# Attention layer: softmax buffer packing for short query blocks, deferred transposes, earlier weight preparation and a rescheduled closing phase

A Trainium2 kernel in Tile, reviewed for correctness before it was run.

## The reference

~~~python
import math
import jax, jax.numpy as jnp
from jax import lax
import numpy as np
D_MODEL = 1024
BATCH = 1
SEQ = 1024
DEPTH = 2
N_MIXERS = 2
N_CONV_LAYERS = (DEPTH + 1) // 2
N_ATTN_LAYERS = DEPTH // 2
WIDTH = D_MODEL
N_PROJ = 4
CONV_K = 3
N_DIFF_HEADS = 8
HEAD_DIM = 64
V_DIM = 2 * HEAD_DIM
N_MAPS = 2 * N_DIFF_HEADS
NUM_BUCKETS = 32
MAX_EXACT = NUM_BUCKETS // 2
REL_MAX_DIST = 128
Q_BLOCK = 128
RMS_EPS = 1e-6
kernel_name = "hybrid_shortconv_diffattn_trunk"
def rmsnorm(x, g):
    xf = x.astype(jnp.float32)
    y = xf * lax.rsqrt(jnp.mean(xf * xf, axis=-1, keepdims=True) + RMS_EPS)
    return (y * g.astype(jnp.float32)).astype(x.dtype)
def t5_causal_bucket(dist):
    d_safe = jnp.maximum(dist, 1).astype(jnp.float32)
    large = MAX_EXACT + (jnp.log(d_safe / MAX_EXACT) / math.log(REL_MAX_DIST / MAX_EXACT)
                         * (NUM_BUCKETS - MAX_EXACT)).astype(jnp.int32)
    large = jnp.minimum(large, NUM_BUCKETS - 1)
    return jnp.where(dist < MAX_EXACT, dist, large)
def lambda_init_for(layer_idx):
    return 0.8 - 0.6 * math.exp(-0.3 * layer_idx)
def short_conv_mixer(h, w_in, w_out, conv_w):
    s = h.shape[1]
    proj = h @ w_in
    b_gate, c_gate, u, z = jnp.split(proj, N_PROJ, axis=-1)
    v = c_gate * u
    vp = jnp.pad(v, ((0, 0), (CONV_K - 1, 0), (0, 0)))
    conv = (vp[:, 0:s] * conv_w[:, 0] + vp[:, 1:s + 1] * conv_w[:, 1]
            + vp[:, 2:s + 2] * conv_w[:, 2])
    y = b_gate * conv * jax.nn.silu(z)
    return y @ w_out
def diff_attn_mixer(h, w_in, w_out, lq1, lk1, lq2, lk2, subln_g, bias_dist, lambda_init):
    bsz, s = h.shape[0], h.shape[1]
    proj = h @ w_in
    q, k, v, z = jnp.split(proj, N_PROJ, axis=-1)
    q = q.reshape(bsz, s, N_MAPS, HEAD_DIM)
    k = k.reshape(bsz, s, N_MAPS, HEAD_DIM)
    v = v.reshape(bsz, s, N_DIFF_HEADS, V_DIM)
    lam = (jnp.exp(jnp.sum(lq1.astype(jnp.float32) * lk1.astype(jnp.float32)))
           - jnp.exp(jnp.sum(lq2.astype(jnp.float32) * lk2.astype(jnp.float32)))
           + lambda_init)
    scale = HEAD_DIM ** -0.5
    n_blk = s // Q_BLOCK
    q_blocks = q.reshape(bsz, n_blk, Q_BLOCK, N_MAPS, HEAD_DIM).transpose(1, 0, 2, 3, 4)
    k_pos = jnp.arange(s, dtype=jnp.int32)
    def block(args):
        q_blk, blk_idx = args
        q_pos = blk_idx * Q_BLOCK + jnp.arange(Q_BLOCK, dtype=jnp.int32)
        logits = jnp.einsum('bqhd,bkhd->bhqk', q_blk, k,
                            preferred_element_type=jnp.float32) * scale
        dist = q_pos[:, None] - k_pos[None, :]
        bias = bias_dist[:, jnp.maximum(dist, 0)].astype(jnp.float32)
        logits = jnp.where(dist[None, None] >= 0, logits + bias[None], -jnp.inf)
        p = jax.nn.softmax(logits, axis=-1).reshape(bsz, N_DIFF_HEADS, 2, Q_BLOCK, s)
        a = p[:, :, 0] - lam * p[:, :, 1]
        o = jnp.einsum('bhqk,bkhe->bqhe', a.astype(v.dtype), v)
        return rmsnorm(o, subln_g) * (1.0 - lambda_init)
    o = lax.map(block, (q_blocks, jnp.arange(n_blk, dtype=jnp.int32)))
    o = o.transpose(1, 0, 2, 3, 4).reshape(bsz, s, N_DIFF_HEADS * V_DIM)
    return (o * jax.nn.silu(z)) @ w_out
def setup_inputs(seed: int = 0) -> dict:
    key = jax.random.key(seed)
    ks = jax.random.split(key, 13)
    f32 = jnp.float32
    x = jax.random.normal(ks[0], (BATCH, SEQ, D_MODEL), f32)
    norm_g = 1.0 + 0.02 * jax.random.normal(ks[1], (DEPTH, D_MODEL), f32)
    w_in = jax.random.normal(ks[2], (DEPTH, D_MODEL, N_PROJ * WIDTH), f32) * D_MODEL ** -0.5
    w_out = jax.random.normal(ks[3], (DEPTH, WIDTH, D_MODEL), f32) * WIDTH ** -0.5
    conv_w = jax.random.normal(ks[4], (N_CONV_LAYERS, WIDTH, CONV_K), f32) * CONV_K ** -0.5
    lambda_q1 = 0.1 * jax.random.normal(ks[5], (N_ATTN_LAYERS, HEAD_DIM), f32)
    lambda_k1 = 0.1 * jax.random.normal(ks[6], (N_ATTN_LAYERS, HEAD_DIM), f32)
    lambda_q2 = 0.1 * jax.random.normal(ks[7], (N_ATTN_LAYERS, HEAD_DIM), f32)
    lambda_k2 = 0.1 * jax.random.normal(ks[8], (N_ATTN_LAYERS, HEAD_DIM), f32)
    subln_g = 1.0 + 0.02 * jax.random.normal(ks[9], (N_ATTN_LAYERS, V_DIM), f32)
    rel_bias = 0.5 * jax.random.normal(ks[10], (NUM_BUCKETS, N_MAPS), f32)
    final_g = 1.0 + 0.02 * jax.random.normal(ks[11], (D_MODEL,), f32)
    return {"x": x, "norm_g": norm_g, "w_in": w_in, "w_out": w_out, "conv_w": conv_w,
            "lambda_q1": lambda_q1, "lambda_k1": lambda_k1, "lambda_q2": lambda_q2,
            "lambda_k2": lambda_k2, "subln_g": subln_g, "rel_bias": rel_bias,
            "final_g": final_g}
def reference(x, norm_g, w_in, w_out, conv_w, lambda_q1, lambda_k1, lambda_q2, lambda_k2,
              subln_g, rel_bias, final_g):
    s = x.shape[1]
    bias_dist = rel_bias[t5_causal_bucket(jnp.arange(s, dtype=jnp.int32))].T
    for i in range(DEPTH):
        h = rmsnorm(x, norm_g[i])
        j = i // N_MIXERS
        if i % N_MIXERS == 0:
            out = short_conv_mixer(h, w_in[i], w_out[i], conv_w[j])
        else:
            out = diff_attn_mixer(h, w_in[i], w_out[i], lambda_q1[j], lambda_k1[j],
                                  lambda_q2[j], lambda_k2[j], subln_g[j], bias_dist,
                                  lambda_init_for(i))
        x = x + out
    return rmsnorm(x, final_g)
_drawn_inputs = setup_inputs
def setup_inputs(seed=0):
    import zlib
    import numpy as np
    out = dict(_drawn_inputs(seed))
    spreads = {}
    factors = {'lambda_q1': 64.0,
     'lambda_q2': 3.051,
     'lambda_k2': 4.731,
     'subln_g': 21.768,
     'final_g': 8.003}
    for name, (base, spread) in spreads.items():
        noise = np.random.default_rng([zlib.crc32(name.encode()), seed]).standard_normal(out[name].shape)
        drawn = base * np.exp(spread * noise) if base else spread * noise
        out[name] = __import__('jax').numpy.asarray(drawn.astype(out[name].dtype))
    for name, factor in factors.items():
        out[name] = (out[name] * factor).astype(out[name].dtype)
    return out
~~~

## The kernel before

This version passed the check below.

Parts that the change does not touch are left out, as marked.

~~~python
import math
from contextlib import ExitStack
import numpy as np
import concourse.bass as bass
import concourse.tile as tile
from concourse import mybir
from concourse._compat import with_exitstack
from concourse.masks import make_identity
F32 = mybir.dt.float32
F32R = mybir.dt.float32r
F16 = mybir.dt.float16
BF16 = mybir.dt.bfloat16
I32 = mybir.dt.int32
AF = mybir.ActivationFunctionType
ALU = mybir.AluOpType
AX = mybir.AxisListType.X
PSUM = bass.MemoryType.PSUM
DRAM = bass.MemoryType.DRAM
P = 128
D = 1024
S = 1024
KC = D // P
NH = 8
HD = 64
NMAPS = 16
NBUCK = 32
EPS = 1e-6
LAM_INIT = 0.8 - 0.6 * math.exp(-0.3)
MASK = -3.0e38
STRIP = 384
class Ring:
    def __init__(self, pool, tags):
        self.pool, self.tags, self.n = pool, tags, 0
    def tile(self, shape, dtype, name):
# ... lines 35 to 37 left out
        return pool.tile(shape, dtype, tag=tag, name=name)
@with_exitstack
def trunk(ctx: ExitStack, tc: tile.TileContext, a: dict, out: bass.AP):
    nc = tc.nc
    V, A, G, T = nc.vector, nc.scalar, nc.gpsimd, nc.tensor
# ... lines 43 to 45 left out
    const = ctx.enter_context(tc.tile_pool(name="const", bufs=1))
    xp = ctx.enter_context(tc.tile_pool(name="xp", bufs=KC))
    wp = ctx.enter_context(tc.tile_pool(name="wp", bufs=1))
    sl = ctx.enter_context(tc.tile_pool(name="sl", bufs=1))
    sm = ctx.enter_context(tc.tile_pool(name="sm", bufs=1))
    dram = ctx.enter_context(tc.tile_pool(name="dram", bufs=1, space=DRAM))
    psm = ctx.enter_context(tc.tile_pool(name="psm", bufs=3, space=PSUM))
    pss = ctx.enter_context(tc.tile_pool(name="pss", bufs=2, space=PSUM))
    psa = ctx.enter_context(tc.tile_pool(name="psa", bufs=1, space=PSUM))
    WARM = 10
# ... lines 56 to 61 left out
    g_sb = const.tile([P, 2, KC], F32, name="g_sb")
    dma(out=g_sb, in_=a["norm_g"])
    ident = const.tile([P, P], F32, name="ident")
    ones_r = const.tile([P, P], F32R, name="ones_r")
    ones = f(ones_r)
    ones16 = const.tile([P, 1], BF16, name="ones16")
    neghalf = const.tile([P, KC], F32, name="neghalf")
    cw = const.tile([P, KC, 3], F32, name="cw")
    fg = const.tile([P, KC], F32, name="fg")
    gsub = const.tile([P, 1], F32, name="gsub")
    rcol = const.tile([P, KC], F32, name="rcol")
    r_bc = const.tile([P, S], F32, name="r_bc")
# ... lines 74 to 84 left out
    zero = sl.tile([P, 512], F16, tag=free[0], name="zero")
    V.memset(zero, 0.0)
    warm = psa.tile([P, 512], F32, tag="av", name="warm")
    for i in range(WARM):
        T.matmul(warm, lhsT=zero[:, :P], rhs=zero, start=True, stop=True)
    def unit(src, dst=None, raw=None, gain=None):
        wr = r_wr.tile([P, D], F32, name="wr") if raw is None else raw
        dma(out=wr, in_=src)
        wh, wl = dst or [wp.tile([P, D], F32R, tag=t, bufs=2, name=t) for t in ("wh", "wl")]
# ... lines 94 to 108 left out
    HALF = (slice(0, 512), slice(512, 1024))
    FULL = ((0, 0, 512), (512, 512, 512))
    def new_x():
        xh = [xp.tile([P, S], F32R, tag="xh", name=f"xh{k}") for k in range(KC)]
        xl = [xp.tile([P, S], F32R, tag="xl", name=f"xl{k}") for k in range(KC)]
# ... lines 114 to 120 left out
    def col_sums(parts, n):
        cps = psa.tile([P, 512], F32, tag="av", name="cps")
# ... lines 123 to 128 left out
    def norm_cols(sqs, n, rdst, tmp=None):
# ... lines 130 to 134 left out
        ms = const.tile([P, KC], F32, tag="ms", bufs=1, name="ms")
        V.tensor_scalar(out=ms[:, :n], in0=cps, scalar1=1.0 / D, scalar2=EPS, op0=ALU.mult, op1=ALU.add)
        G.tensor_tensor(out=rdst, in0=ms[:, :n], in1=neghalf[:, :n], op=ALU.pow)
    def spread(r, tiles, eng):
        n = r.shape[-1]
        rh = const.tile([P, 2, 4], F32R, tag="rh", bufs=2, name="rh")
# ... lines 141 to 146 left out
    def rows(tiles, n, at=None):
        pool, tag = at or (psa, "av")
        bps = pool.tile([P, 512], F32, tag=tag, name="bps")
# ... lines 150 to 152 left out
    def norm_rows(rsrc, dst, n, tags, at=None):
        for b0 in range(0, n, 4):
            nb = min(4, n - b0)
            dgs = sl.tile([P, 2, nb, P], F32R, tag=tags[b0 // 4 % len(tags)], name="dg")
# ... lines 157 to 162 left out
    x2d = dram.tile([KC, P, S], F32, name="x2d")
    rrd = dram.tile([NH, 2, 512], F32, name="rrd")
    yd = dram.tile([NH, 2, P, 512], F32, name="yd")
    stripd = dram.tile([NMAPS, STRIP], F32, name="stripd")
# ... lines 167 to 169 left out
    w3 = [(sl.tile([P, D], F32R, tag=y_tags[7 + 3 * u], name="w3h"),
           sl.tile([P, D], F32R, tag=y_tags[8 + 3 * u], name="w3l"),
           sl.tile([P, D], F32, tag=y_tags[9 + 3 * u], name="w3r")) for u in range(3)]
    ps3 = [[(pss.tile([P, 1024], F32, tag="sc", name="big"), FULL)],
           [(pss.tile([P, 1024], F32, tag="sc", name="big"), FULL)],
           [(psm.tile([P, 512], F32, tag="mm", name="mm"), ((0, 0, 512),)),
            (psm.tile([P, 512], F32, tag="mm", name="mm"), ((0, 512, 512),))]]
    acc = sl.tile([P, S], F32, tag=t_acc, name="acc")
# ... lines 178 to 180 left out
    def load_x(k):
        xrs[k] = r_xr.tile([P, S], F32, name="xr")
        for s in pieces(k):
            dma(out=xrs[k][:, s], in_=a["xT"][k][:, s])
    def split_x(k):
# ... lines 186 to 193 left out
        sq = sl.tile([P, S], F32, tag=t_sq, name="sq")
        A.activation(out=sq, in_=xr, func=AF.Square)
        G.tensor_tensor(out=acc, in0=acc, in1=sq, op=ALU.add)
    for k2 in range(0, KC, 2):
        s2 = slice(k2 * P, (k2 + 2) * P)
        for u, (wh, wl, wr) in enumerate(w3):
            dma(out=wr[:, s2], in_=a["w_in0"][u][:, s2])
            if u == 0:
                load_x(k2)
        load_x(k2 + 1)
        for u, (wh, wl, wr) in enumerate(w3):
            A.activation(out=wh[:, s2], in_=wr[:, s2], func=AF.Copy)
            G.tensor_tensor(out=wl[:, s2], in0=wr[:, s2], in1=f(wh)[:, s2], op=ALU.subtract)
        for k in (k2, k2 + 1):
            split_x(k)
# ... lines 209 to 213 left out
    with tc.high_priority(offset=100):
        norm_cols([acc], KC, rcol, (r_xr.tile([P, S], F32, name="r1"), r_xr.tile([P, S], BF16, name="r2")))
        norm_rows(rcol, r_bc, KC, [t_acc, t_xr[0]])
    r2 = sl.tile([P, S], F32, tag=t_r2, name="r2")
    V.tensor_tensor(out=r2, in0=r_bc, in1=r_bc, op=ALU.mult)
    yh = [sl.tile([P, S], F32R, tag=y_tags[2 * k], name=f"yh{k}") for k in range(KC)]
    yl = [sl.tile([P, S], F32R, tag=y_tags[2 * k + 1], name=f"yl{k}") for k in range(KC)]
    for c in range(KC):
        ps = {}
        for gi, gname in enumerate("cuzb"):
            if c == 0 and gi < 3:
                ps[gname] = [pt[:, o:o + 512] for pt, rng in ps3[gi] for o, _, _ in rng]
            else:
                wh, wl = unit(a["w_in0"][4 * c + gi])
                pt = pss.tile([P, 1024], F32, tag="sc", name="big")
                mm3(pt, wh, wl, xh, xl, FULL)
                ps[gname] = [pt[:, s] for s in HALF]
            if gname == "c":
                crs = []
                for i, s in enumerate(HALF):
                    cr = sm.tile([P, 512], F32, tag="hi", bufs=2, name="cr")
                    if c == 0:
                        A.activation(out=cr, in_=ps["c"][i], func=AF.Copy)
                    else:
                        V.tensor_tensor(out=cr, in0=ps["c"][i], in1=r2[:, s], op=ALU.mult)
                    crs.append(cr)
            elif gname == "u":
                v = sl.tile([P, S], F32, tag=t_v, name="v")
                for i, s in enumerate(HALF):
                    V.tensor_tensor(out=v[:, s], in0=ps["u"][i], in1=crs[i], op=ALU.mult)
                if c == 0:
                    V.tensor_tensor(out=v, in0=v, in1=r2, op=ALU.mult)
                t = r_t.tile([P, S], F32, name="t")
# ... lines 247 to 250 left out
            elif gname == "z":
                zs = []
                for i, s in enumerate(HALF):
                    zr = sm.tile([P, 512], F32, tag="lo", bufs=2, name="zr")
                    V.tensor_tensor(out=zr, in0=ps["z"][i], in1=r_bc[:, s], op=ALU.mult)
                    th = sm.tile([P, 512], F32, tag=("dgh", "dgl")[i], name="th")
                    A.activation(out=th, in_=zr, func=AF.Tanh, scale=0.5)
                    V.scalar_tensor_tensor(out=th, in0=th, scalar=1.0, in1=zr, op0=ALU.add, op1=ALU.mult)
                    G.tensor_tensor(out=th, in0=th, in1=r_bc[:, s], op=ALU.mult)
                    zs.append(th)
                for i, s in enumerate(HALF):
                    G.tensor_tensor(out=t[:, s], in0=t[:, s], in1=zs[i], op=ALU.mult)
            else:
                for i, s in enumerate(HALF):
                    V.tensor_tensor(out=t[:, s], in0=ps["b"][i], in1=t[:, s], op=ALU.mult)
                A.activation(out=yh[c], in_=t, func=AF.Copy)
                V.tensor_tensor(out=yl[c], in0=t, in1=f(yh[c]), op=ALU.subtract)
    rb = sl.tile([NBUCK, NMAPS], F32, tag=t_r2, name="rb")
    dma(out=rb, in_=a["rel_bias"])
    oh = sl.tile([NBUCK, 256], F32, tag=t_sq, name="oh")
    dma(out=oh, in_=a["onehot"])
    bias_ps = psa.tile([P, 512], F32, tag="av", name="bias_ps")
    T.matmul(bias_ps[:NMAPS, :256], lhsT=rb, rhs=oh, start=True, stop=True)
    strip = sl.tile([NMAPS, STRIP], F32, tag=t_v, name="strip")
    V.memset(strip[:, :P - 1], MASK)
    V.tensor_copy(out=strip[:, P - 1:P + 255], in_=bias_ps[:NMAPS, :256])
    V.memset(strip[:, P + 255:], 0.0)
    dma(out=stripd, in_=strip)
    lq = sl.tile([P, 4, HD], F32, tag=t_r2, name="lq")
    dma(out=lq, in_=a["lam"].unsqueeze(0).partition_broadcast(P))
    lp = sl.tile([P, 2, HD], F32, tag=t_v, name="lp")
    V.tensor_tensor(out=lp, in0=lq[:, 0:4:2, :], in1=lq[:, 1:4:2, :], op=ALU.mult)
    ls = const.tile([P, 2], F32, name="ls")
    V.reduce_sum(out=ls, in_=lp, axis=AX)
    le = const.tile([P, 2], F32, name="le")
    A.activation(out=le, in_=ls, func=AF.Exp)
    lam = const.tile([P, 1], F32, name="lam")
    V.tensor_tensor(out=lam, in0=le[:, 0:1], in1=le[:, 1:2], op=ALU.subtract)
    V.tensor_scalar(out=lam, in0=lam, scalar1=LAM_INIT, scalar2=None, op0=ALU.add)
    lab = const.tile([P, 1], F32, name="lab")
    V.scalar_tensor_tensor(out=lab, in0=lam, scalar=-1.0, in1=lam, op0=ALU.mult, op1=ALU.max)
    V.tensor_scalar(out=lab, in0=lab, scalar1=1.0, scalar2=None, op0=ALU.add)
    V.reciprocal(out=lab, in_=lab)
    cc = const.tile([P, 1], F32, name="cc")
    V.tensor_scalar(out=cc, in0=lab, scalar1=2.0 ** 14, scalar2=None, op0=ALU.mult)
    nlam = const.tile([P, 1], F32, name="nlam")
    V.tensor_scalar(out=nlam, in0=lam, scalar1=-1.0, scalar2=None, op0=ALU.mult)
    ec2 = const.tile([P, 1], F32, name="ec2")
    V.tensor_scalar(out=ec2, in0=cc, scalar1=cc, scalar2=EPS, op0=ALU.mult, op1=ALU.mult)
    V.tensor_scalar(out=ec2, in0=ec2, scalar1=1e-37, scalar2=None, op0=ALU.max)
    xh, xl = new_x()
    r_x2 = Ring(sl, [t_t[0], t_v])
    acc = sl.tile([P, S], F32, tag=t_acc, name="acc")
    for d in range(KC):
        wh, wl = unit(a["w_out0"][d])
        xr = r_xr.tile([P, S], F32, name="xr")
        dma(out=xr, in_=a["xT"][d])
        pt = pss.tile([P, 1024], F32, tag="sc", name="big")
        mm3(pt, wh, wl, yh, yl, FULL)
        x2 = r_x2.tile([P, S], F32, name="x2")
        V.tensor_tensor(out=x2, in0=pt, in1=xr, op=ALU.add)
        A.activation(out=xh[d], in_=x2, func=AF.Copy, scale=g_sb[:, 1, d:d + 1])
        V.scalar_tensor_tensor(out=xl[d], in0=x2, scalar=g_sb[:, 1, d:d + 1], in1=f(xh[d]),
                               op0=ALU.mult, op1=ALU.subtract)
        dma(out=x2d[d], in_=x2)
        if d == 0:
            A.activation(out=acc, in_=x2, func=AF.Square)
        else:
            sq = sl.tile([P, S], F32, tag=t_sq, name="sq")
# ... lines 320 to 322 left out
    def input_norm(between):
        norm_cols([acc, sq], KC, rcol, (r_xr.tile([P, S], F32, name="r1"), r_xr.tile([P, S], BF16, name="r2")))
        between()
        norm_rows(rcol, r_bc, KC, [t_acc, t_xr[0]], (pss, "sc"))
    heads = [dict() for _ in range(NH)]
    L7 = NH - 1
    NS = 8 * NH
    own = (slice(0, HD), slice(HD, P))
    r_wr.tags.append("wr1")
    class Unit:
        def __init__(self, src):
            self.src = src
        def load(self):
            self.wr = r_wr.tile([P, D], F32, name="wr")
            dma(out=self.wr, in_=self.src)
        def prep(self):
            self.wh, self.wl = (wp.tile([P, D], F32R, tag=t, bufs=2, name=t) for t in ("wh", "wl"))
            A.activation(out=self.wh, in_=self.wr, func=AF.Copy)
            G.tensor_tensor(out=self.wl, in0=self.wr, in1=f(self.wh), op=ALU.subtract)
    class Half:
        def __init__(self, unit, half):
            self.unit, self.half, self.s = unit, half, HALF[half]
        def mm(self, at=None):
            pool, tag = at or (psm, "mm")
            self.pt = pool.tile([P, 512], F32, tag=tag, name="mm")
            mm3(self.pt, self.unit.wh, self.unit.wl, xh, xl, ((0, self.s.start, 512),))
# ... lines 349 to 351 left out
    class Key(Half):
# ... lines 353 to 355 left out
        def low(self, m, eng):
            kt = heads[self.h]["k"][m]
            eng.tensor_tensor(out=self.lo[own[m]], in0=self.tq[own[m]], in1=f(kt)[own[m], self.s], op=ALU.subtract)
            dma(out=f(kt)[own[1 - m], self.s], in_=f(self.lo)[own[m]])
        def first(self):
            if not self.half:
                heads[self.h]["k"] = [r_k.tile([P, S], F32R, name="kt") for m in range(2)]
            self.tq = sm.tile([P, 512], F32, tag="hi", bufs=2, name="tq")
            V.scalar_tensor_tensor(out=self.tq, in0=self.pt, scalar=HD ** -0.5, in1=r_bc[:, self.s],
                                   op0=ALU.mult, op1=ALU.mult)
            self.lo = sm.tile([P, 512], F32R, tag="lo", bufs=2, name="lo")
# ... lines 367 to 371 left out
    class Query(Half):
# ... lines 373 to 375 left out
        def first(self):
            tq = sm.tile([P, 512], F32, tag="hi", bufs=2, name="tq")
            V.tensor_tensor(out=tq, in0=self.pt, in1=r_bc[:, self.s], op=ALU.mult)
            tiles = heads[self.h].setdefault("q", {})
            for m in range(2):
                qt = tiles[m, self.half] = r_q.tile([P, 2, 512], F32R, name="qt")
                A.activation(out=qt[own[m], 0, :], in_=tq[own[m]], func=AF.Copy)
                G.tensor_tensor(out=qt[own[m], 1, :], in0=tq[own[m]], in1=f(qt)[own[m], 0, :], op=ALU.subtract)
                dma(out=f(qt)[own[1 - m], ::-1, :], in_=f(qt)[own[m]])
    class Gate(Half):
        def __init__(self, unit, half, h):
            super().__init__(unit, half)
            self.h = h
        def first(self):
            self.zr = sm.tile([P, 512], F32, tag="hi", bufs=2, name="zr")
            V.tensor_tensor(out=self.zr, in0=self.pt, in1=r_bc[:, self.s], op=ALU.mult)
            if self.h == L7:
                if not self.half:
                    sz7.append(r_k.tile([P, S], F32, name="sz7"))
                self.th = sz7[0][:, self.s]
            else:
                self.th = sm.tile([P, 512], F32, tag="tq", name="th")
            A.activation(out=self.th, in_=self.zr, func=AF.Tanh, scale=0.5)
        def third(self):
            V.scalar_tensor_tensor(out=self.th, in0=self.th, scalar=1.0, in1=self.zr, op0=ALU.add, op1=ALU.mult)
            if self.h < L7:
                self.multiply()
        def multiply(self):
            o = heads[self.h]["o"][:, self.s]
            for factor in (rbs.pop((self.h, self.half)), self.th):
                G.tensor_tensor(out=o, in0=o, in1=factor, op=ALU.mult)
            if self.h < L7 - 1:
                dma(out=yd[self.h, self.half], in_=o)
    sz7, rbs = [], {}
    class Values:
        def __init__(self, units, j, part):
            self.units, self.j, self.part, self.n = units, j, part, 0
            self.tps = (2 * part, 2 * part + 1)
        def mm(self):
            u = self.n
            if u == 0:
                self.pts = {tp: psm.tile([P, 2, 256], F32, tag="mm", name="mm") for tp in self.tps}
                if not self.part:
                    vh, vl = (r_v.tile([P, KC, 256], F16, name="vt") for part in range(2))
                    us = sm.tile([P, 2], F32, tag="us", bufs=2, name="us")
                    for h in (2 * self.j, 2 * self.j + 1):
                        heads[h]["v"] = vh, vl, us
            wh, wl = self.units[u].wh, self.units[u].wl
            for tp in self.tps:
                for i in range(2):
                    ts = slice((2 * tp + i) * P, (2 * tp + i + 1) * P)
                    for k in range(4 * u, 4 * u + 4):
                        kk = slice((k % 4) * 256, (k % 4 + 1) * 256)
                        for x, w in ((xh, wh), (xh, wl), (xl, wh)):
                            T.matmul(self.pts[tp][:, i, :], lhsT=x[k][:, ts], rhs=w[:, kk],
                                     start=(k == 0 and i == 0 and x is xh and w is wh),
                                     stop=(k == KC - 1 and x is xl), skip_group_check=True)
            self.n += 1
        def squares(self, u):
            sqs = []
            if u == 0:
                self.aux = sm.tile([P, 2, 256], F32, tag="aux", name="aux")
            for k in range(4 * u, 4 * u + 4):
                if k % 2 == 0:
                    sqs.append(sm.tile([P, 2, 256], F32, tag="lo", bufs=2, name="sqs"))
                A.activation(out=sqs[-1][:, k % 2, :], in_=f(self.units[u].wh)[:, (k % 4) * 256:(k % 4 + 1) * 256],
                             func=AF.Square, scale=g_sb[:, 1, k:k + 1])
            self.sqs = sqs
        def sums(self, u):
# ... lines 445 to 447 left out
            else:
                V.tensor_tensor(out=a_, in0=a_, in1=b_, op=ALU.add)
                V.tensor_tensor(out=self.aux, in0=self.aux, in1=a_, op=ALU.add)
                self.sq = sm.tile([P, 256], F32R, tag="sqw", name="sq")
                V.tensor_tensor(out=self.sq, in0=self.aux[:, 0, :], in1=self.aux[:, 1, :], op=ALU.add)
        def bound(self):
            nps = psa.tile([P, 512], F32, tag="av", name="nps")
            T.matmul(nps[:, :256], lhsT=ones_r, rhs=self.sq, start=True, stop=True)
            half = self.aux[:, 0, :].bitcast(I32)
            srow = self.aux[:, 1, :]
# ... lines 458 to 465 left out
        def second(self):
            if self.n < 2:
                return
            if not self.part:
                self.bound()
                heads[2 * self.j]["srow"] = self.aux[:, 1, :]
            vh, vl, us = heads[2 * self.j]["v"]
            srow = heads[2 * self.j]["srow"]
            for tp in self.tps:
                pt = self.pts[tp]
                bs = slice(2 * tp, 2 * tp + 2)
                tv = sm.tile([P, 2, 256], F32, tag="hi", bufs=2, name="tv")
# ... lines 478 to 480 left out
                A.activation(out=vh[:, bs, :], in_=tv, func=AF.Copy)
                G.tensor_tensor(out=vl[:, bs, :], in0=tv, in1=vh[:, bs, :], op=ALU.subtract)
            if not self.part:
                V.reduce_sum(out=us, in_=self.sd, axis=AX)
                V.reciprocal(out=us, in_=us)
        third = first
    evict = []
    def scores(h, qb):
        hd = heads[h]
        L = (qb + 1) * P
        n = max(256, L)
        st = sm.tile([P, 2], F32, tag="st", bufs=4, name="st")
        p1_ = r_p1.tile([P, S], F32, name="p1")
        p2_ = r_p2.tile([P, S], F32, name="p2")
        near = slice(max(0, L - 256), L)
        nw = min(256, L)
        off = 128 if qb == 4 else 0
        for maps in ((0, 1),) if n <= 512 else ((0,), (1,)):
            sc = pss.tile([P, len(maps), 1024 // len(maps)], F32, tag="sc", name="sc")[:, :, off:]
            for i, m in enumerate(maps):
                qt = hd["q"][m, qb // 4]
                kt = hd["k"][m]
                ts = slice((qb % 4) * P, (qb % 4 + 1) * P)
                cuts = sorted({0, min(n, 512 - off), n})
                for c0, c1_ in zip(cuts, cuts[1:]):
# ... lines 506 to 508 left out
            ms = slice(maps[0], maps[-1] + 1)
            V.tensor_tensor(out=sc[:, :, near], in0=sc[:, :, near], in1=hd["bias"][:, ms, nw - 1::-1], op=ALU.add)
            nm = sm.tile([P, 2], F32, tag="nm", bufs=4, name="nm")
            V.tensor_reduce(out=nm[:, ms], in_=sc[:, :, :L], axis=AX, op=ALU.max, negate=True)
            for i, m in enumerate(maps):
                A.activation(out=(p1_, p2_)[m][:, :L], in_=sc[:, i, :L], func=AF.Exp, bias=nm[:, m:m + 1],
                             accum_out=st[:, m:m + 1])
        hd["p", qb] = p1_, p2_, st
    def differences(h, qb):
        hd = heads[h]
        L = (qb + 1) * P
        p1_, p2_, st = hd.pop(("p", qb))
        cs = sm.tile([P, 2], F32, tag="cs", bufs=2, name="cs")
        V.reciprocal(out=cs, in_=st)
        V.tensor_scalar(out=cs[:, 1:2], in0=cs[:, 1:2], scalar1=st[:, 0:1], scalar2=nlam, op0=ALU.mult, op1=ALU.mult)
        V.tensor_scalar(out=cs[:, 0:1], in0=cs[:, 0:1], scalar1=cc, scalar2=None, op0=ALU.mult)
        V.scalar_tensor_tensor(out=p1_[:, :L], in0=p2_[:, :L], scalar=cs[:, 1:2], in1=p1_[:, :L],
                               op0=ALU.mult, op1=ALU.add)
        p16 = p2_.bitcast(F16)
        ah, al = p16[:, :L], p16[:, L:2 * L]
        if qb >= 5:
            A.activation(out=p1_[:, :L], in_=p1_[:, :L], func=AF.Copy, scale=cs[:, 0:1])
            A.activation(out=ah, in_=p1_[:, :L], func=AF.Copy)
            G.tensor_tensor(out=al, in0=p1_[:, :L], in1=ah, op=ALU.subtract)
        else:
            A.activation(out=ah, in_=p1_[:, :L], func=AF.Copy, scale=cs[:, 0:1])
            V.scalar_tensor_tensor(out=al, in0=p1_[:, :L], scalar=cs[:, 0:1], in1=ah, op0=ALU.mult, op1=ALU.subtract)
        at = p1_.bitcast(F16).rearrange("p (b q) -> p b q", q=P)
        dma(out=at[:, :2 * qb + 2, :], in_=p16[:, :2 * L], transpose=True)
        hd["at", qb] = at
    def values(h, g):
        hd = heads[h]
        es = slice((h % 2) * P, (h % 2 + 1) * P)
        vh, vl, us = hd["v"]
        av = psa.tile([P, 512], F32, tag="av", name="av")
        for qi in range(2):
            qb = 2 * g + qi
            at = hd["at", qb]
            for kb in range(qb + 1):
                for v, r in ((vh, kb), (vh, qb + 1 + kb), (vl, kb)):
                    T.matmul(av[:, qi * P:(qi + 1) * P], lhsT=v[:, kb, es], rhs=at[:, r, :],
                             start=(kb == 0 and r == 0 and v is vh), stop=(kb == qb and v is vl))
        if "o" not in hd:
            hd["o"] = r_z.tile([P, S], F32, name="o")
        evict.append(lambda: V.tensor_scalar(out=hd["o"][:, g * 256:(g + 1) * 256], in0=av[:, :256], scalar1=us[:, h % 2:h % 2 + 1],
                                             scalar2=None, op0=ALU.mult))
    def head_squares(h, half):
        sq = sm.tile([P, 512], F32, tag="dgh", name="sqo")
        A.activation(out=sq, in_=heads[h]["o"][:, HALF[half]], func=AF.Square)
        return sq
    def head_sums(h, half, sq):
        cps = col_sums([sq], 4)
        def rest():
            rr = sm.tile([P, 4], F32, tag="rr", bufs=2, name="rr")
            V.tensor_scalar(out=rr, in0=cps, scalar1=1.0 / P, scalar2=ec2, op0=ALU.mult, op1=ALU.add)
            G.tensor_tensor(out=rr, in0=rr, in1=neghalf[:, 0:4], op=ALU.pow)
            return rr
        evict.append(lambda: rrs.append((h, half, rest())))
    rrs, last_squares = [], []
    def store_factors():
        while rrs and rrs[0][0] < L7:
            h, half, rr = rrs.pop()
            with nc.allow_non_contiguous_dma(reason="512 single elements"):
                dma(out=rrd[h, half].rearrange("(b p) -> p b", p=P), in_=rr)
    def fetch_factors(h, half):
        rbs[h, half] = rb = sm.tile([P, 512], F32, tag="dgl", name="rb")
        dma(out=rb, in_=rrd[h, half].unsqueeze(0).partition_broadcast(P))
    def bias_of(h):
        heads[h]["bias"] = bias = sm.tile([P, 2, 256], F32, tag="bias", bufs=2, name="bias")
        src = stripd[2 * h:2 * h + 1, :]
        dma(out=bias, in_=bass.AP(src.tensor, src.offset, [[1, P], [STRIP, 2], [1, 256]]))
    plan, units = {}, []
    def unit_of(src, step):
        units.append([step, step, Unit(src)])
        return units[-1]
    def add(kind, h, steps):
        cls, base = {"k": (Key, NH), "q": (Query, 0), "z": (Gate, 2 * NH)}[kind]
        u = unit_of(a["w_in1"][base + h], steps[0])
        u[1] = steps[1]
        for half, step in enumerate(steps):
            plan[step] = cls(u[2], half, h)
    def add_v(j, part, steps):
# ... lines 591 to 598 left out
    for h in range(1, NH):
        s0 = 8 * h + 2
        if h < L7:
            add_v((h + 1) // 2, (h + 1) % 2, (s0, s0 + 1))
            add("k", h + 1, (s0 + 2, s0 + 4))
            add("q", h + 1, (s0 + 3, s0 + 5))
            add("z", h - 1, (s0 + 6, s0 + 7))
        else:
            add("z", L7, (s0, s0 + 1))
            add("z", h - 1, (s0 + 2, s0 + 3))
    units.sort(key=lambda x: x[0])
    loads, preps, when = {}, {}, {}
    for i, (_, _, u) in enumerate(units):
        when[i] = max(units[i - 2][1] + 1, when[i - 1], -1) if i > 1 else -9
        preps.setdefault(when[i], []).append(u)
        loads.setdefault(max(when[i - 2] + 1, -1) if i > 1 else -9, []).append(u)
    fetches = {}
    for t, half in plan.items():
        if isinstance(half, Gate) and half.h < L7:
            fetches.setdefault(t - 1 + half.half, []).append((half.h, half.half))
    def step(s, score=True):
        h, qb = divmod(s, 8)
        for u in loads.get(s, ()):
            u.load()
        todo, evict[:] = evict[:], []
        for fn in todo:
            fn()
        last = plan.get(s - 1)
        sqo = None
        if s % 4 == 3 and 0 <= s - 7:
            ph, pqb = divmod(s - 7, 8)
            sqo = ph, pqb // 4, head_squares(ph, pqb // 4)
        if last:
            last.first()
        half = plan.get(s)
        bounds = isinstance(half, Values) and not half.part
        if bounds:
            half.squares(int(half is last))
        if score:
            scores(h, qb)
        if bounds:
            half.sums(int(half is last))
        for u in preps.get(s, ()) if s else ():
            u.prep()
        if isinstance(last, Values) and last is not half:
            last.second()
        if half and s:
            half.mm()
        if last and not isinstance(last, Values):
            last.second()
        if 0 <= s - 1 < NS - 1:
# ... lines 650 to 653 left out
        ph, pqb = divmod(s - 4, 8)
        if s % 2 == 0 and 0 <= s - 4 < NS:
            values(ph, pqb // 2)
        if sqo and s < NS - 1:
            head_sums(*sqo)
        elif sqo:
            last_squares[:] = sqo
        if qb == 6 and h < L7 and score:
            bias_of(h + 1)
        for what in fetches.get(s, ()):
            fetch_factors(*what)
    def prelude():
        for u in loads[-9]:
            u.load()
        units[0][2].prep()
        units[1][2].prep()
        for u in loads[-1]:
            u.load()
        for s in (-4, -3, -2):
            plan[s].mm()
        def between():
            for u in preps[-1]:
                u.prep()
            plan[-1].mm((pss, "sc"))
        input_norm(between)
# ... lines 679 to 683 left out
        bias_of(0)
        for u in preps[0]:
            u.prep()
        plan[0].mm()
    yh, yl = [], []
    def split_y(h, half, yr):
        s = HALF[half]
        A.activation(out=yh[h][:, s], in_=yr, func=AF.Copy)
        V.tensor_tensor(out=yl[h][:, s], in0=yr, in1=f(yh[h])[:, s], op=ALU.subtract)
    raw_y = {}
    def fetch_y(h, half):
        raw_y[h, half] = yr = r_raw[0].tile([P, 2, 512], F32, name="yr")
        for i in range(2):
            dma(out=yr[:, i, :], in_=yd[h + i, half])
    def splits(h, half):
        yr = raw_y.pop((h, half))
# ... lines 700 to 702 left out
    def fetch_w(d):
        raw_w[d] = r_raw[0].tile([P, D], F32, name="wr")
        dma(out=raw_w[d], in_=a["w_out1"][d])
    def prep_w(d):
        wr = raw_w.pop(d)
        if d < 2:
            wh, wl = (wp.tile([P, D], F32R, tag=t, bufs=2, name=t) for t in ("wh", "wl"))
        else:
            wh, wl = (sl.tile([P, D], F32R, tag=t, name="wo") for t in wtags[d])
        A.activation(out=wr, in_=wr, func=AF.Copy, scale=gsub)
        A.activation(out=wh, in_=wr, func=AF.Copy)
        V.tensor_tensor(out=wl, in0=wr, in1=f(wh), op=ALU.subtract)
        wo[d] = wh, wl
    residuals, wanted = [], []
    def fetch_residual(d, t0, n):
        xr = sm.tile([P, n], F32, tag=("hi", "lo")[d % 2], bufs=2, name="xr")
        dma(out=xr, in_=x2d[d][:, t0:t0 + n])
        residuals.append(xr)
    def out_take(d, pt, t0, n, x3s, accs):
        xr = residuals.pop(0)
# ... lines 723 to 726 left out
        if not accs:
            acc = sm.tile([P, n], F32, tag="tq", name="acc") if n == 512 else sm.tile([P, n], F32, tag="bias", bufs=2, name="acc")
            accs.append(acc)
            A.activation(out=acc, in_=x3, func=AF.Square)
        else:
            sq = sm.tile([P, n], F32, tag="aux", name="sq")
            A.activation(out=sq, in_=x3, func=AF.Square)
            if d < KC - 1:
                G.tensor_tensor(out=accs[0], in0=accs[0], in1=sq, op=ALU.add)
            else:
                accs.append(sq)
        A.activation(out=x3, in_=x3, func=AF.Copy, scale=fg[:, d:d + 1])
    def finish(t0, n, x3s, accs):
        nb = n // P
        end = t0 + n == S
        rc = const.tile([P, 4], F32, tag="rc", bufs=2, name="rc")
        tmp = None if end else (sm.tile([P, n], F32, tag="dgl", name="r1"), sm.tile([P, n], BF16, tag="sqw", name="r2"))
        norm_cols(accs, nb, rc[:, :nb], tmp)
        yield
        rt = None if end else r_bc[:, t0:t0 + n]
        rps = norm_rows(rc, rt, nb, r_z.tags[1:])
        yield
        eng, r = (V, rps[:, :n]) if end else (G, rt)
        for d in range(0, KC, 2):
            pair = x3s[d // 2]
            eng.tensor_tensor(out=pair, in0=pair, in1=r.unsqueeze(1).to_broadcast([P, 2, n]), op=ALU.mult)
            if not end:
                yield
            dma(out=out[d:d + 2, :, t0:t0 + n].rearrange("d p t -> p d t"), in_=pair)
        yield
    def x3_tiles(tags, n):
        tiles = [sl.tile([P, 1024 // n, n], F32, tag=tag, name="x3") for tag in tags]
# ... lines 759 to 761 left out
    def last_factors(half, tag):
        (_, _, rr), = rrs
        rrs.clear()
        dg = sl.tile([P, 2, 4, P], F32R, tag=tag, name="dg")
        dgs = dg[:, 0], dg[:, 1]
        spread(rr, dgs, V)
        def rest(bps):
            o7 = heads[L7]["o"][:, HALF[half]]
            for i, dg in enumerate(dgs):
                T.matmul(bps, lhsT=ones_r, rhs=dg.rearrange("p a b -> p (a b)"), start=(i == 0), stop=(i == 1))
            V.tensor_tensor(out=o7, in0=bps, in1=o7, op=ALU.mult)
            split_y(L7, half, o7)
        return rest
    def gate_last(half):
        o7 = heads[L7]["o"][:, HALF[half]]
        V.tensor_tensor(out=o7, in0=o7, in1=sz7[0][:, HALF[half]], op=ALU.mult)
    wo, wtags, r_raw = {}, {}, []
    pts = {}
    def layer1():
        prelude()
        for s in range(NS):
            step(s)
            if s >= 56:
                closing(s)
        tail()
    def closing(s):
        if s == 56:
            n = r_q.n
            q0, q1, q2, q3, spare = (r_q.tags[(n + 1 + i) % 5] for i in range(5))
            r_raw.append(Ring(sl, [spare, (wp, "wr0"), (wp, "wr1")]))
            pb = [r_p2.tags[(r_p2.n + i) % 3] for i in (1, 2, 0)]
            wtags.update({2: r_v.tags[:2], 3: (q0, q1), 4: (r_k.tags[1], pb[0]), 5: (q2, q3), 6: r_k.tags[2:],
                          7: (pb[1], pb[2])})
            fetch_w(2)
        elif s == 57:
            prep_w(2)
        elif s == 59:
            fetch_w(3)
            fetch_w(0)
        elif s == 60:
            prep_w(3)
            prep_w(0)
        elif s == 61:
            yh[:], yl[:] = new_x()
            fetch_y(0, 0)
            fetch_y(2, 0)
        elif s == 62:
            splits(0, 0)
            fetch_w(1)
            fetch_y(4, 0)
        elif s == 63:
            splits(2, 0)
            differences(L7, 7)
            for d in (0, 2, 3):
                pts[d] = psm.tile([P, 512], F32, tag="mm", name="mm")
                part(pts[d], d, 0, 512, (0, 1))
            for t0, n in ((0, 512), (512, 256), (768, 256)):
                order = (0, 2, 3, 1, 4, 5, 6, 7) if not t0 else range(KC)
                wanted.extend((d, t0, n) for d in order)
    def tail():
# ... lines 822 to 825 left out
        step(NS, False)
        rest = last_factors(0, r_p1.tags[4])
        splits(4, 0)
        split_y(L7 - 1, 0, heads[L7 - 1]["o"][:, HALF[0]])
        prep_w(1)
        fetch_w(4)
        fetch_w(5)
        for i in range(3):
            fetch_residual(*wanted.pop(0))
        for d in (0, 2, 3):
            part(pts[d], d, 0, 512, (4, 5, 6))
        pts[1] = pss.tile([P, 512], F32, tag="sc", name="big")
        part(pts[1], 1, 0, 512, range(7))
        step(NS + 1, False)
        rest(psa.tile([P, 512], F32, tag="av", name="bps"))
        prep_w(4)
        prep_w(5)
        fetch_w(6)
        fetch_w(7)
        pts[4] = pss.tile([P, 512], F32, tag="sc", name="big")
        part(pts[4], 4, 0, 512, range(7))
        step(NS + 2, False)
        step(NS + 3, False)
        x3a = x3_tiles([r_p1.tags[4], r_p1.tags[0], r_p1.tags[1], r_z.tags[0]], 512)
        accs = []
        for d in (0, 2, 3, 1, 4):
            part(pts[d], d, 0, 512, (7,))
            out_take(d, pts[d], 0, 512, x3a, accs)
        fetch_y(0, 1)
        prep_w(6)
        prep_w(7)
        fetch_y(2, 1)
        fetch_y(4, 1)
        pts[5] = psm.tile([P, 512], F32, tag="mm", name="mm")
        part(pts[5], 5, 0, 512, range(KC))
        head_sums(*last_squares)
        step(NS + 4, False)
        gate_last(1)
        rest = last_factors(1, r_v.tags[2])
        split_y(L7 - 1, 1, heads[L7 - 1]["o"][:, HALF[1]])
        out_take(5, pts[5], 0, 512, x3a, accs)
        splits(0, 1)
        pt = psm.tile([P, 512], F32, tag="mm", name="mm")
        part(pt, 6, 0, 512, range(KC))
        rest(psa.tile([P, 512], F32, tag="av", name="bps"))
# ... lines 871 to 873 left out
        pt = psm.tile([P, 512], F32, tag="mm", name="mm")
# ... lines 875 to 877 left out
        for t0, tags in ((512, r_v.tags[2:]), (768, r_p1.tags[2:4])):
            x3b = x3_tiles(tags, 256)
            accs = []
            for d in range(KC):
                pt = psm.tile([P, 512], F32, tag="mm", name="mm")
# ... lines 883 to 921 left out
def kernel(**inputs):
# ... lines 923 to 926 left out
    for name, arr in _layout(inputs).items():
        arrays[f"in_{name}"] = arr
        aps[name] = nc.dram_tensor(f"in_{name}", arr.shape, mybir.dt.from_np(arr.dtype), kind="ExternalInput").ap()
    out = nc.dram_tensor("out_T", (KC, P, S), F32, kind="ExternalOutput").ap()
    with tile.TileContext(nc, schedule_with_timeline_sim=True) as tc:
        trunk(tc, aps, out)
    r = run(nc, [arrays], core_ids=[0])
# ... lines 934 to 936 left out
~~~

## The change

For the first four query blocks of a head, the two softmax maps now share one 4 KiB tile. This frees slots in the second probability ring, and for most heads the per-head normalisation factors are broadcast into those slots. The low-part subtraction and DMA transpose of the long blocks move to the next step, so that they stay out of the way of more urgent work. Weight splits needed one step later are prepared at the start of the step, and the raw loads follow them. In the last eight steps, the fetches are issued before each step's work and the splits stay after it.

~~~diff
--- before.py
+++ after.py
@@ -489,10 +489,14 @@
         hd = heads[h]
         L = (qb + 1) * P
         n = max(256, L)
         st = sm.tile([P, 2], F32, tag="st", bufs=4, name="st")
-        p1_ = r_p1.tile([P, S], F32, name="p1")
-        p2_ = r_p2.tile([P, S], F32, name="p2")
+        if qb < 4:
+            p12 = r_p1.tile([P, 2, 512], F32, name="p1")
+            p1_, p2_ = p12[:, 0, :], p12[:, 1, :]
+        else:
+            p1_ = r_p1.tile([P, S], F32, name="p1")
+            p2_ = r_p2.tile([P, S], F32, name="p2")
         near = slice(max(0, L - 256), L)
         nw = min(256, L)
         off = 128 if qb == 4 else 0
         for maps in ((0, 1),) if n <= 512 else ((0,), (1,)):
@@ -513,8 +517,9 @@
             for i, m in enumerate(maps):
                 A.activation(out=(p1_, p2_)[m][:, :L], in_=sc[:, i, :L], func=AF.Exp, bias=nm[:, m:m + 1],
                              accum_out=st[:, m:m + 1])
         hd["p", qb] = p1_, p2_, st
+    turns = []
     def differences(h, qb):
         hd = heads[h]
         L = (qb + 1) * P
         p1_, p2_, st = hd.pop(("p", qb))
@@ -528,15 +533,21 @@
         ah, al = p16[:, :L], p16[:, L:2 * L]
         if qb >= 5:
             A.activation(out=p1_[:, :L], in_=p1_[:, :L], func=AF.Copy, scale=cs[:, 0:1])
             A.activation(out=ah, in_=p1_[:, :L], func=AF.Copy)
-            G.tensor_tensor(out=al, in0=p1_[:, :L], in1=ah, op=ALU.subtract)
         else:
             A.activation(out=ah, in_=p1_[:, :L], func=AF.Copy, scale=cs[:, 0:1])
             V.scalar_tensor_tensor(out=al, in0=p1_[:, :L], scalar=cs[:, 0:1], in1=ah, op0=ALU.mult, op1=ALU.subtract)
-        at = p1_.bitcast(F16).rearrange("p (b q) -> p b q", q=P)
-        dma(out=at[:, :2 * qb + 2, :], in_=p16[:, :2 * L], transpose=True)
-        hd["at", qb] = at
+        def turn():
+            if qb >= 5:
+                G.tensor_tensor(out=al, in0=p1_[:, :L], in1=ah, op=ALU.subtract)
+            at = p1_.bitcast(F16).rearrange("p (b q) -> p b q", q=P)
+            dma(out=at[:, :2 * qb + 2, :], in_=p16[:, :2 * L], transpose=True)
+            hd["at", qb] = at
+        if qb < 5 or h == L7:
+            turn()
+        else:
+            turns.append(turn)
     def values(h, g):
         hd = heads[h]
         es = slice((h % 2) * P, (h % 2 + 1) * P)
         vh, vl, us = hd["v"]
@@ -569,10 +580,18 @@
         while rrs and rrs[0][0] < L7:
             h, half, rr = rrs.pop()
             with nc.allow_non_contiguous_dma(reason="512 single elements"):
                 dma(out=rrd[h, half].rearrange("(b p) -> p b", p=P), in_=rr)
+    rb2 = []
     def fetch_factors(h, half):
-        rbs[h, half] = rb = sm.tile([P, 512], F32, tag="dgl", name="rb")
+        if h == L7 - 1:
+            rb = sm.tile([P, 512], F32, tag="dgl", name="rb")
+        elif half:
+            rb = rb2[0][:, 1, :]
+        else:
+            rb2[:] = [r_p2.tile([P, 2, 512], F32, name="rb")]
+            rb = rb2[0][:, 0, :]
+        rbs[h, half] = rb
         dma(out=rb, in_=rrd[h, half].unsqueeze(0).partition_broadcast(P))
     def bias_of(h):
         heads[h]["bias"] = bias = sm.tile([P, 2, 256], F32, tag="bias", bufs=2, name="bias")
         src = stripd[2 * h:2 * h + 1, :]
@@ -606,31 +625,39 @@
         else:
             add("z", L7, (s0, s0 + 1))
             add("z", h - 1, (s0 + 2, s0 + 3))
     units.sort(key=lambda x: x[0])
-    loads, preps, when = {}, {}, {}
-    for i, (_, _, u) in enumerate(units):
+    loads, preps, early, when, soon = {}, {}, {}, {}, {}
+    for i, (use, _, u) in enumerate(units):
         when[i] = max(units[i - 2][1] + 1, when[i - 1], -1) if i > 1 else -9
-        preps.setdefault(when[i], []).append(u)
-        loads.setdefault(max(when[i - 2] + 1, -1) if i > 1 else -9, []).append(u)
+        soon[i] = when[i] > 0 and use == when[i] + 1
+        (early if soon[i] else preps).setdefault(when[i], []).append(u)
+        loads.setdefault(max(when[i - 2] + (not soon[i - 2]), -1) if i > 1 else -9, []).append(u)
     fetches = {}
     for t, half in plan.items():
-        if isinstance(half, Gate) and half.h < L7:
+        if isinstance(half, Gate) and half.h < L7 - 1:
+            fetches.setdefault(t - 1 - half.half, []).append((half.h, half.half))
+        elif isinstance(half, Gate) and half.h < L7:
             fetches.setdefault(t - 1 + half.half, []).append((half.h, half.half))
     def step(s, score=True):
         h, qb = divmod(s, 8)
-        for u in loads.get(s, ()):
-            u.load()
+        for u in early.get(s, ()):
+            u.prep()
         todo, evict[:] = evict[:], []
         for fn in todo:
             fn()
         last = plan.get(s - 1)
         sqo = None
         if s % 4 == 3 and 0 <= s - 7:
             ph, pqb = divmod(s - 7, 8)
             sqo = ph, pqb // 4, head_squares(ph, pqb // 4)
+        for fn in turns:
+            fn()
+        turns.clear()
         if last:
             last.first()
+        for u in loads.get(s, ()):
+            u.load()
         half = plan.get(s)
         bounds = isinstance(half, Values) and not half.part
         if bounds:
             half.squares(int(half is last))
@@ -779,37 +806,43 @@
     pts = {}
     def layer1():
         prelude()
         for s in range(NS):
+            if s >= 56:
+                opening(s)
             step(s)
             if s >= 56:
                 closing(s)
         tail()
-    def closing(s):
+    def opening(s):
         if s == 56:
-            n = r_q.n
-            q0, q1, q2, q3, spare = (r_q.tags[(n + 1 + i) % 5] for i in range(5))
+            q0, q1, q2, q3, spare = (r_q.tags[(r_q.n + 1 + i) % 5] for i in range(5))
             r_raw.append(Ring(sl, [spare, (wp, "wr0"), (wp, "wr1")]))
-            pb = [r_p2.tags[(r_p2.n + i) % 3] for i in (1, 2, 0)]
-            wtags.update({2: r_v.tags[:2], 3: (q0, q1), 4: (r_k.tags[1], pb[0]), 5: (q2, q3), 6: r_k.tags[2:],
-                          7: (pb[1], pb[2])})
+            wtags.update({2: r_v.tags[:2], 3: (q0, q1), 5: (q2, q3), 6: r_k.tags[2:]})
             fetch_w(2)
-        elif s == 57:
-            prep_w(2)
         elif s == 59:
             fetch_w(3)
             fetch_w(0)
+        elif s == 61:
+            fetch_y(0, 0)
+            fetch_y(2, 0)
+        elif s == 62:
+            fetch_w(1)
+        elif s == 63:
+            fetch_y(4, 0)
+    def closing(s):
+        if s == 56:
+            pb = [r_p2.tags[(r_p2.n + i) % 3] for i in (1, 2, 0)]
+            wtags.update({4: (r_k.tags[1], pb[0]), 7: (pb[1], pb[2])})
+        elif s == 57:
+            prep_w(2)
         elif s == 60:
             prep_w(3)
             prep_w(0)
         elif s == 61:
             yh[:], yl[:] = new_x()
-            fetch_y(0, 0)
-            fetch_y(2, 0)
         elif s == 62:
             splits(0, 0)
-            fetch_w(1)
-            fetch_y(4, 0)
         elif s == 63:
             splits(2, 0)
             differences(L7, 7)
             for d in (0, 2, 3):
~~~

## The check

The check is the build for the chip, then a run in the instruction-level simulator with its race detector on. The run must end, and the outputs must be finite and agree with the reference within bounds. The ways it can end:

A. it passes
B. a data race: two accesses to the same memory (SBUF, PSUM or DRAM) that nothing orders, a PSUM bank conflict among them
C. a semaphore race: a wait that different increments can meet, or an increment or clear that is not ordered with a wait and can change what the wait sees
D. deadlock or hang: instructions wait on each other for ever, whether the build finds the cycle, the simulator stops, or the run times out
E. NaN or inf turns up in an output or on the way
F. wrong values: finite, but they differ from the reference by more than the check allows
G. a read of memory that was never written or still holds another tile's data, or an access out of bounds
H. the build refuses the kernel: no space, an operand or instruction that the hardware rules do not allow, or a check of the builder such as low-precision accumulation
I. the chip stops the program with an error

## The review, before the run

**`r_q` tags in `opening(56)` (least trusted).** `r_q.n` was read after `step(56)`; it is now read before.
- `plan[55]` is head 7's second `Query` half, and its `first()` runs in `step(56)` and takes two `r_q` tiles. The counter is therefore 30 now, where it was 32.
- With 32, `spare` was tag 2 (a finished head 6 tile), `q0, q1` were head 7's first-half tiles, and `q2, q3` its second-half tiles.
- With 30, `spare` is tag 0, which query tile 30 takes inside step 56. `q0` is tag 1, which tile 31 takes. `q1` is the free tag 2, and `q2, q3` are the first-half tags.

The tags no longer match their lifetimes. Tile still orders every slot, so the question is whether the slot waits form a cycle. Three edges run backwards in program order:
- Query tile 30 waits for `raw_w[2]`, released by `prep_w(2)` in `closing(57)`. That prep needs its own DMA, `gsub` and `r_v.tags[:2]`, last read by head 5's values at step 50. Nothing there depends on tile 30.
- `fetch_y(0, 0)` waits for tile 30's last reader, `scores(7, 7)`. Its consumer `splits(0, 0)` feeds only `yh`, `yl` and later raw tiles.
- The `wh` of `prep_w(3)` waits for tile 31, also until `scores(7, 7)`. That delays `raw_y(2, 0)` and `splits(2, 0)`, neither of which feeds scores.

`scores(7, 7)` needs its second-half query tiles, K, the bias, PSUM `sc`, the `r_p1` slot freed by `values(7, 1)` and an `r_p2` slot. Of the three delayed items, these wait by data and slots only on the first, query tile 30. The graph is acyclic; the cost is lateness.

**`r_p2` ring, three tags.** A middle head takes blocks 4 to 7, then `rb`.
- `rb` reuses block 5's slot. That block's `turn` runs early in step 8h+7, and the fetch is at the end of the same step.
- `rb` is next displaced by block 6 of the next head, at 8h+14. Gates at 8h+8 and 8h+9 should have consumed it by about 8h+11.
- `pb` is taken after step 56, with four allocations left (steps 60 to 63). Order (1, 2, 0) again names the tags of steps 61, 62 and 63.

**Factor fetch.** Both halves fall at step 8h+7, with half 0 first by the insertion order of `plan`, so `rb2[0]` exists for half 1. Half 1's sums come at 8h+3 and its evict at 8h+4, so its `rrd` store should precede the fetch.

**Deferred turns.** For blocks 5, 6 and 7, `turn` runs at 8h+7, 8h+8 and 8h+9. Their values run at 8h+8 and 8h+10, later in the step. Head 7 turns at once, including the explicit `differences(L7, 7)`. Each closure binds its own call's locals.

**Packed tile.** L is at most 512, so `p16[:, :2 * L]` fits 1024 fp16 and `at` needs at most eight 128-column blocks. Source and destination of the transpose are disjoint halves. `r_p1` still allocates once per step, so the tail's fixed tags hold. The size-changing `bitcast` now acts on a sliced view; the only sliced bitcast shown before keeps the element size. The inner run is contiguous and the offset scales exactly, so it should build.

**Early preparation.** In the steady state, for offsets from s0, the second V unit prepares at 0, K at 1, Q at 2 and Z at 5. Their loads fall at -3, -1, 0 and 1, so no `prep` precedes its `load`. The displaced `wh`/`wl` readers lie in earlier steps. `when[i] > 0` leaves the prelude lists alone.

**Closing fetches.** The `r_raw` order is unchanged. `yd` for heads 0 to 5, half 0, is written before its fetch. The `wr` slots are free after the splits at 56 and 58.

**Numerics.** Every arithmetic instruction keeps its operands and dtypes.

A 79%, B 3%, C 1%, D 8%, E 1%, F 2%, G 2%, H 4%, I 0%.
Forecast: A.

## The result

The version deadlocked.

~~~text
DeadlockException: Deadlock detected!
Tile qt_7862 (needed by I-7863, InstActivation from kernel.py::382) is waiting for a slot of tag 'q0' of pool 'sl' (bufs=1); all of that tag's slots are held by wr_7853.
Tile sc_8020 (needed by I-8021, InstMatmult from kernel.py::511) is waiting for a slot of tag 'sc' (without tag= or offset=, a tile's tag is its name) of pool 'pss' (bufs=2); all of that tag's slots are held by sc_7872, sc_7962.
If the tiles on a line above must be live at the same time, raise bufs= for their tag or give some of them another tag.
  line 964, in kernel: with tile.TileContext(nc, schedule_with_timeline_sim=True) as tc:
~~~

## The repair

A later version passed the same check. Against the failing version:

~~~diff
--- before.py
+++ after.py
@@ -809,19 +809,19 @@
         for s in range(NS):
             if s >= 56:
                 opening(s)
             step(s)
             if s >= 56:
                 closing(s)
         tail()
     def opening(s):
         if s == 56:
-            q0, q1, q2, q3, spare = (r_q.tags[(r_q.n + 1 + i) % 5] for i in range(5))
+            q0, q1, q2, q3, spare = (r_q.tags[(r_q.n + 3 + i) % 5] for i in range(5))
             r_raw.append(Ring(sl, [spare, (wp, "wr0"), (wp, "wr1")]))
             wtags.update({2: r_v.tags[:2], 3: (q0, q1), 5: (q2, q3), 6: r_k.tags[2:]})
             fetch_w(2)
         elif s == 59:
             fetch_w(3)
             fetch_w(0)
         elif s == 61:
             fetch_y(0, 0)
             fetch_y(2, 0)
~~~

## Why

**The fault.** `opening(56)` runs before `step(56)` and picks the raw-weight slot with `(r_q.tags[(r_q.n + 1 + i) % 5] for i in range(5))`. The old code evaluated this after `step(56)`. The offset stayed `+ 1` although the counter now reads two lower.

**The arithmetic.** Each query half takes two `r_q` tiles. Head 7's second half is `plan[55]`, from `add("q", h + 1, (s0 + 3, s0 + 5))` with h = 6. Its `first()` runs in step 56 and takes tiles 30 and 31, on tag indices 0 and 1.
- Old code: counter 32, `spare` = 37 % 5 = 2. That is tile 27's tag, whose last reader is `scores(6, 7)` in step 55.
- Failing code: counter 30, `spare` = 35 % 5 = 0. That is the tag tile 30 is about to need, which fits the message's `'q0'`.

**Code order.**
1. The holder `wr_7853` comes first. `fetch_w(2)` in `opening(56)` is the only raw weight fetch that takes `spare` before `tail()`.
2. The waiter `qt_7862` follows, in `step(56)`.
3. The release comes last. `wr` is last read by `prep_w(2)` in `closing(57)`, which starts with `A.activation(out=wr, in_=wr, func=AF.Copy, scale=gsub)`.

So I-7863, an ScalarE activation, waits for a slot that cannot be freed before later ScalarE work has run. With ScalarE stopped at I-7863, that work never runs.

**The second line of the message.** Numbers appear to be shared by tiles and instructions. From `qt_7862`, the first map's activation, subtract and DMA are 7863 to 7865. The second `qt` with its three instructions is 7866 to 7869. Then `st`, the packed tile and `sc` give 7870, 7871 and 7872.

`sc_7872` therefore belongs to `scores(7, 0)`. In these steps only `scores` takes tag `sc`, once per step while `qb < 4`. So `sc_7962` is step 57 and `sc_8020` is step 58. The first two are held until their `AF.Exp` activations, which also come after I-7863 on ScalarE. TensorE stops at the third. This line is a consequence: `scores(7, 0)` reads first-half query tiles and has no data link to `qt_7862`.

**The repair.** It changes only `+ 1` to `+ 3`, and 30 + 3 = 32 + 1. `spare` is tag 2 again, free before `opening(56)`, and `q0` to `q3` are tags 3, 4, 0 and 1 as before. This is a cure: the raw tile no longer stands in front of a query tile written later in code.

It also removes a second collision. With `+ 1`, `q0` was tag 1, so the `wh` of `prep_w(3)` in `closing(60)` would have had to wait for tile 31, read until `scores(7, 7)`. That write is on ScalarE ahead of the later exponentials and would probably have stopped in the same way (not run).

**Not at fault.** The packed tile, the deferred `turn`, the factor tiles on `r_p2`, the `early` and `soon` lists and the early `fetch_w(2)` itself all remain in the passing version.

**Not settled.** The body of `Ring.tile` and the tag list of `r_q` are left out; five tags taken in turn fit both the code and the message. That ScalarE could not pass I-7863 is inferred from the unreleased `sc` tiles. The message does not print the engine's queue.

## On a chip

The build stops, so this version never reaches a chip. If the same order were emitted with semaphore waits, ScalarE would probably hang: the Trainium skill's "TensorE: Matmul & The Clock Gate" page says its queue is strict FIFO, so an instruction that waits for a later one on that engine is never released.

## The review in hindsight

The review named the cause, with the right counter values (30 for 32) and the right collision, and called it the least trusted place. It then gave D 8% and chose A.

The edge "Query tile 30 waits for `raw_w[2]`, released by `prep_w(2)` in `closing(57)`" was right. The step that went wrong is closing it with "Nothing there depends on tile 30" and "The graph is acyclic; the cost is lateness." Only data and slot edges were put into that graph. That conclusion assumes, unchecked, that the scheduler would run `prep_w(2)` past the blocked query write.

The code shows the missing edge. The write `A.activation(out=qt[own[m], 0, :], in_=tq[own[m]], func=AF.Copy)` and the first two instructions of `prep_w` are all on `A`, and the query write comes first. Its input `tq` comes from earlier code, and the message names the slot as what it waits for. Adding ScalarE's code order closes the cycle at once.

The same omission passed over the third edge. The `wh` write of `prep_w(3)` is also on `A`, ahead of the exponentials that `scores(7, 5)` to `scores(7, 7)` need to free their `sc` slots.

Its checks of the other changes agree with the repaired version, which keeps them all and passed.

## What to carry to other kernels

When a block of code moves across a call, recompute every expression in it that reads a counter the call advances; an offset that was right after the call can be wrong before it. For each slot, place holder, waiter and the holder's last reader in code order. Where the engine's code order is fixed, as in a `tc.manual_schedule()` region: if the last reader comes after the waiter, and it or anything it needs runs after the waiter on the waiter's engine, expect a deadlock, even when no data edge closes the loop (here the last reader is on VectorE, but it needs the two ScalarE activations of `prep_w(2)`).
